# State-space, convolution and gated feed-forward layers over prompt and sample tokens

A Trainium2 kernel in Tile, and a series of changes to it. Each change is traced through the code, then its result is given.

The kernel keeps activations feature-major, with 1072 token columns in two halves of 536, and in `dense` multiplies in float32r with each operand split into a high and a low part, three matmuls per product. Weights stream through `weight`, which loads `raw`, rounds it on the scalar engine and forms the low part on the vector or GpSimd engine, with `WB = 3` buffers for each part. Nearly all activation tiles share one tag `s` of 64 slots, the residual stream `xres` holds sixteen of them to the end, and eight PSUM banks take the matmul outputs. Some feed-forward features run half by half, so that convolution and layer-norm generators, advanced by `tick()` and finished by `drain()`, can be issued between their matmuls. The framework orders all engines and DMAs from the recorded accesses of each tile.

## The inputs

The reference program's inputs, by name, type and shape:

~~~text
x_prompt: float32 [1, 1024, 1024]
x_sample: float32 [8, 4, 1024]
state_ssm_re: float32 [1, 8, 32, 64]
state_ssm_im: float32 [1, 8, 32, 64]
state_sconv: float32 [1, 8, 2, 512]
state_cconv: float32 [1, 8, 30, 1024]
state_ffn: float32 [2, 8, 2, 2816]
meta_tokens: float32 [16, 1024]
norm_mix: float32 [2, 1024]
norm_ffn: float32 [2, 1024]
norm_final: float32 [1024]
w_in_even: float32 [1, 1024, 2048]
ssm_lam_re: float32 [1, 32, 64]
ssm_lam_im: float32 [1, 32, 64]
ssm_log_dt: float32 [1, 32]
ssm_b_re: float32 [1, 32, 64, 16]
ssm_b_im: float32 [1, 32, 64, 16]
ssm_c_re: float32 [1, 32, 16, 64]
ssm_c_im: float32 [1, 32, 16, 64]
ssm_d: float32 [1, 512]
w_glu: float32 [1, 512, 512]
b_glu: float32 [1, 512]
w_sconv: float32 [1, 3, 512]
w_out_even: float32 [1, 1024, 1024]
w_conf_pw1: float32 [1, 1024, 2048]
b_conf_pw1: float32 [1, 2048]
w_conf_dw: float32 [1, 31, 1024]
conf_ln_g: float32 [1, 1024]
conf_ln_b: float32 [1, 1024]
w_conf_pw2: float32 [1, 1024, 1024]
b_conf_pw2: float32 [1, 1024]
w_ffn_up: float32 [2, 1024, 5632]
w_ffn_conv: float32 [2, 3, 2816]
w_ffn_down: float32 [2, 2816, 1024]
~~~

## The kernel

This version passes the check below.

~~~python
import math
from contextlib import ExitStack
import numpy as np
import concourse.bacc as bacc
import concourse.bass as bass
import concourse.tile as tile
from concourse import mybir
from concourse.bass_utils import run_bass_kernel_spmd
from concourse.masks import make_identity
F32 = mybir.dt.float32
F32R = mybir.dt.float32r
AF = mybir.ActivationFunctionType
ALU = mybir.AluOpType
PSUM = bass.MemoryType.PSUM
DRAM = bass.MemoryType.DRAM
P = 128
D = 1024
KT = D // P
NP_ = 1040
NS = 8
DS = 4
T = NP_ + NS * DS
HT = T // 2
HP1 = NP_ - HT
BLK = ((0, 272), (272, 264))
BOTH = (0, 1)
FF = 2816
FT = FF // P
Q = 8
NC = NP_ // Q
G = 32
GP = G // 2
ST = 64
SI = 16
UC = NC + 2 * NS
YC = NC + NS
APAD = 2 + NP_ + NS * 6
EPS = 1e-6
PI = math.pi
W31 = 30
MUL, ADD, SUB = ALU.mult, ALU.add, ALU.subtract
SPLIT0, SPLIT1 = 16, 16
NSLOT = 64
WB = 3
GS = 4
def grp(lo, hi, n):
    return [list(range(f, f + n)) for f in range(lo, hi, n)]
SHARED = (grp(0, FT - SPLIT0, 2), grp(SPLIT1, FT, 2))
HALVED = (grp(FT - SPLIT0, FT, GS), grp(0, SPLIT1, GS))
def build(nc, tc, ctx, a):
    sm = ctx.enter_context(tc.tile_pool(name="sm", bufs=1))
    sl = ctx.enter_context(tc.tile_pool(name="sl", bufs=1))
    wp = ctx.enter_context(tc.tile_pool(name="wp", bufs=3))
    ps = ctx.enter_context(tc.tile_pool(name="ps", bufs=8, space=PSUM))
    dr = ctx.enter_context(tc.tile_pool(name="dr", bufs=1, space=DRAM))
    V, A, PL, PE, SY = nc.vector, nc.scalar, nc.gpsimd, nc.tensor, nc.sync
    def slot(name, shape=None, dt=F32):
        shape = shape or [P, HT]
        assert math.prod(shape[1:]) <= 576
        t = sl.tile([P, 576], dt, tag="s", name=name, bufs=NSLOT)
        v = t[:shape[0], :math.prod(shape[1:])]
        if len(shape) > 2:
            n = " ".join(f"d{i}" for i in range(len(shape) - 1))
            v = v.rearrange(f"p ({n}) -> p {n}", **{f"d{i}": shape[i + 1] for i in range(len(shape) - 2)})
        return v
    def big(name, shape):
        n = math.prod(shape[1:])
        t = sl.tile([P, Q * UC], F32, tag="b", name=name, bufs=4)
        v = t[:shape[0], :n]
        if len(shape) > 2:
            n = " ".join(f"d{i}" for i in range(len(shape) - 1))
            v = v.rearrange(f"p ({n}) -> p {n}", **{f"d{i}": shape[i + 1] for i in range(len(shape) - 2)})
        return v
    def small(name, shape):
        return sm.tile(shape, F32, tag=name, name=name)
    def bank(name):
        return ps.tile([P, 512], F32, tag="ps", name=name)
    def load(name, shape):
        t = small(name, shape)
        SY.dma_start(t, a[name])
        return t
    def tt(o, x, y, op, e=V):
        e.tensor_tensor(o, x, y, op=op)
    def bc_(ap, n, shape):
        return ap.unsqueeze(n).to_broadcast(shape)
    state = dict(n=0, cyc=(V, PL))
    def weight(name, idx):
        raw = wp.tile([P, 1024], F32, tag="raw", name="raw", bufs=2)
        SY.dma_start(raw, a[name][idx])
        h = wp.tile([P, 1024], F32R, tag="wh", name="wh", bufs=WB)
        l = wp.tile([P, 1024], F32R, tag="wl", name="wl", bufs=WB)
        A.activation(h, raw, AF.Copy)
        e = state["cyc"][state["n"] % len(state["cyc"])]
        state["n"] += 1
        tt(l, raw, h.bitcast(F32), SUB, e)
        return h, l
    def dense(pairs, halves=BOTH):
        banks = {(hf, b): bank("mm") for hf in halves for b in range(2)}
        n = len(pairs)
        for k, (wh, wl, x) in enumerate(pairs):
            for i in range(3):
                for hf in halves:
                    xx = x[hf][1 if i == 1 else 0]
                    for b, (t0, n_) in enumerate(BLK):
                        PE.matmul(banks[hf, b][:, :n_], wl if i == 2 else wh, xx[:, t0:t0 + n_],
                                  start=(k == 0 and i == 0), stop=(k == n - 1 and i == 2))
        return banks
    def wslice(w, k):
        return w[0][:, k * P:(k + 1) * P], w[1][:, k * P:(k + 1) * P]
    def full_k(w, xs, halves=BOTH):
        return dense([wslice(w, k) + (xs[k],) for k in range(KT)], halves)
    def split(src, name, scale=None, eng=V):
        h = slot(name + "h", dt=F32R)
        l = slot(name + "l", dt=F32R)
        if scale is None:
            A.activation(h, src, AF.Copy)
            tt(l, src, h.bitcast(F32), SUB, eng)
        else:
            A.activation(h, src, AF.Copy, scale=scale)
            V.scalar_tensor_tensor(l, src, scale, h.bitcast(F32), op0=MUL, op1=SUB)
        return h, l
    def evac(dst, banks, hf, rs):
        for b, (t0, n) in enumerate(BLK):
            tt(dst[:, t0:t0 + n], banks[hf, b][:, :n], rs[hf][:, t0:t0 + n], MUL)
    ident = small("ident", [P, P])
    make_identity(nc, ident)
    ones = small("ones", [P, P])
    PL.memset(ones, 1.0 / D)
    eps = small("eps", [P, 1])
    PL.memset(eps, EPS)
    hpi = small("hpi", [P, 1])
    PL.memset(hpi, PI / 2)
    gam = load("gam", [P, 5, KT])
    def tick():
        for f in state.get("fill", ()):
            f[2] += f[1]
            while f[2] >= 1:
                f[2] -= 1
                next(f[0], None)
    def fill(*gens):
        state["fill"] = [[g, r, 0.0] for g, r in gens]
    def drain():
        for f in state.pop("fill", ()):
            for _ in f[0]:
                pass
    class Norm:
        def __init__(self):
            self.acc = {}
        def add(self, x, hf, eng=PL):
            sq = slot("sq")
            A.activation(sq, x, AF.Square)
            if hf not in self.acc:
                self.acc[hf] = sq
            else:
                tt(self.acc[hf], self.acc[hf], sq, ADD, eng)
        def rstd(self, hf):
            r = slot("rstd")
            for t0, n in BLK:
                b = bank("nrm")
                PE.matmul(b[:, :n], ones, self.acc[hf][:, t0:t0 + n], start=True, stop=True)
                A.activation(r[:, t0:t0 + n], b[:, :n], AF.Sqrt, bias=eps)
                V.reciprocal(r[:, t0:t0 + n], r[:, t0:t0 + n])
            return r
    w0 = weight("w_in", 0)
    xs = []
    nm = Norm()
    xraw = []
    for k in range(KT):
        xh = [slot("x") for _ in BOTH]
        for hf in BOTH:
            A.dma_start(xh[hf], a["x"][:, k, hf * HT:(hf + 1) * HT])
        xs.append([split(xh[hf], "xn", gam[:, 0, k:k + 1]) for hf in BOTH])
        xraw.append(xh)
    for k in range(KT):
        for hf in BOTH:
            nm.add(xraw[k][hf], hf, (V, PL)[hf])
    rstd = [nm.rstd(hf) for hf in BOTH]
    pk = slot("pk", [P, 36, GP])
    npk = [0]
    def carve(n):
        npk[0] += n
        return pk[:, npk[0] - n:npk[0]]
    lpk = carve(3)
    SY.dma_start(lpk, a["lpk"])
    lre, lim, ldt = [lpk[:, i] for i in range(3)]
    bcb, bcc = slot("bcb", [P, 2, GP, SI]), slot("bcc", [P, 2, GP, SI])
    SY.dma_start(bcb, a["bc"][:, 0:2])
    SY.dma_start(bcc, a["bc"][:, 2:4])
    dmat = load("dmat", [32, GP])
    dmask = load("dmask", [32, SI])
    h0 = load("h0", [P, 2, GP, NS])
    dt, are, aim, mag, rho, kk, aab = [carve(1)[:, 0] for _ in range(7)]
    A.activation(dt, ldt, AF.Exp)
    tt(are, lre, dt, MUL)
    tt(aim, lim, dt, MUL)
    A.activation(mag, are, AF.Exp)
    A.activation(rho, are, AF.Exp, scale=float(Q))
    MAGIC = 12582912.0
    V.tensor_scalar(kk, aim, 1.0 / (2 * PI), MAGIC, op0=MUL, op1=ADD)
    V.tensor_scalar(kk, kk, MAGIC, None, op0=SUB)
    c1 = 6.28125
    c2 = float(np.float32(np.round((2 * PI - c1) * 2 ** 20) / 2 ** 20))
    c3 = 2 * PI - c1 - c2
    for c in (c1, c2, c3):
        V.scalar_tensor_tensor(aim, kk, -c, aim, op0=MUL, op1=ADD)
    V.tensor_scalar(aim, aim, 3.1415925, -3.1415925, op0=ALU.min, op1=ALU.max)
    V.scalar_tensor_tensor(aab, aim, -1.0, aim, op0=MUL, op1=ALU.max)
    cs = carve(2)
    A.activation(cs[:, 1], aim, AF.Sin)
    A.activation(cs[:, 0], aab, AF.Sin, bias=hpi, scale=-1.0)
    t1, t2 = carve(4), carve(4)
    pk2 = slot("pk2", [P, 36, GP])
    pw = [pk2[:, 0:9], pk2[:, 9:18]]
    npw = pk2[:, 18:27]
    e2s = slot("e2", [P, 8, 2, GP])
    V.memset(pw[0][:, 0], 1.0)
    V.memset(pw[1][:, 0], 0.0)
    tt(pw[0][:, 1], mag, cs[:, 0], MUL)
    tt(pw[1][:, 1], mag, cs[:, 1], MUL)
    for n in (1, 2, 4):
        br, bi = [bc_(pw[c][:, n], 1, [P, n, GP]) for c in range(2)]
        ar, ai = pw[0][:, 1:1 + n], pw[1][:, 1:1 + n]
        tt(t1[:, :n], ar, br, MUL)
        tt(t2[:, :n], ai, bi, MUL)
        tt(pw[0][:, 1 + n:1 + 2 * n], t1[:, :n], t2[:, :n], SUB)
        tt(t1[:, :n], ar, bi, MUL)
        tt(t2[:, :n], ai, br, MUL)
        tt(pw[1][:, 1 + n:1 + 2 * n], t1[:, :n], t2[:, :n], ADD)
    V.tensor_scalar(npw, pw[1], -1.0, None, op0=MUL)
    def csquare(o, i):
        tt(t1[:, 0:2], i, i, MUL)
        tt(t1[:, 2], t1[:, 0], t1[:, 1], SUB)
        V.scalar_tensor_tensor(t1[:, 3], i[:, 0], 2.0, i[:, 1], op0=MUL, op1=MUL)
        tt(t2[:, 0:2], t1[:, 2:4], t1[:, 2:4], MUL)
        tt(t2[:, 2], t2[:, 0], t2[:, 1], ADD)
        V.tensor_scalar(t2[:, 3], t2[:, 2], -0.5, 1.5, op0=MUL, op1=ADD)
        tt(o, t1[:, 2:4], bc_(t2[:, 3], 1, [P, 2, GP]), MUL)
    cs2, cs4 = carve(2), carve(2)
    csquare(cs2, cs)
    csquare(cs4, cs2)
    csquare(e2s[:, 0], cs4)
    for i in range(1, 8):
        csquare(e2s[:, i], e2s[:, i - 1])
    nre = carve(1)[:, 0]
    V.tensor_scalar(nre, pw[0][:, 1], 1.0, None, op0=SUB)
    nim = pw[1][:, 1]
    tt(t1[:, 0], lre, lre, MUL)
    tt(t1[:, 1], lim, lim, MUL)
    tt(t1[:, 0], t1[:, 0], t1[:, 1], ADD)
    V.reciprocal(t1[:, 0], t1[:, 0])
    ff = carve(2)
    tt(t1[:, 1], nre, lre, MUL)
    tt(t1[:, 2], nim, lim, MUL)
    tt(t1[:, 1], t1[:, 1], t1[:, 2], ADD)
    tt(ff[:, 0], t1[:, 1], t1[:, 0], MUL)
    tt(t1[:, 1], nim, lre, MUL)
    tt(t1[:, 2], nre, lim, MUL)
    tt(t1[:, 1], t1[:, 1], t1[:, 2], SUB)
    tt(ff[:, 1], t1[:, 1], t1[:, 0], MUL)
    bb, bt = slot("bb", [P, 2, GP, SI]), slot("bt", [P, 2, GP, SI])
    fr, fi = [bc_(ff[:, c], 2, [P, GP, SI]) for c in range(2)]
    tt(bt[:, 0], bcb[:, 0], fr, MUL)
    tt(bt[:, 1], bcb[:, 1], fi, MUL)
    tt(bb[:, 0], bt[:, 0], bt[:, 1], SUB)
    tt(bt[:, 0], bcb[:, 1], fr, MUL)
    tt(bt[:, 1], bcb[:, 0], fi, MUL)
    tt(bb[:, 1], bt[:, 0], bt[:, 1], ADD)
    bd = [slot("bd", [P, GP, 2 * SI]) for _ in range(2)]
    for c in range(2):
        PL.memset(bd[c], 0.0)
        for g2 in range(2):
            hp = slice(g2 * ST, (g2 + 1) * ST)
            V.tensor_copy(bd[c][hp, :, g2 * SI:(g2 + 1) * SI], bb[hp, c])
    dm = small("dm", [32, GP, SI])
    tt(dm, bc_(dmat, 2, [32, GP, SI]), bc_(dmask, 1, [32, GP, SI]), MUL)
    pst = small("pst", [P, 2, GP])
    sst = small("sst", [P, 2, GP, NS])
    def s5_const(q):
        g0 = 4 * q
        gs = slice(g0, g0 + 4)
        x1, x2 = slot("x1", [P, 4, 9, SI]), slot("x2", [P, 4, 9, SI])
        vb = [slot("vb", [P, 4, Q, SI]) for _ in range(2)]
        pr, pi = [bc_(pw[c][:, 0:8, gs].rearrange("p n g -> p g n"), 3, [P, 4, Q, SI]) for c in range(2)]
        br, bi = [bc_(bb[:, c, gs], 2, [P, 4, Q, SI]) for c in range(2)]
        y1, y2 = x1[:, :, 0:8], x2[:, :, 0:8]
        tt(y1, pr, br, MUL)
        tt(y2, pi, bi, MUL)
        tt(vb[0], y1, y2, SUB)
        tt(y1, pr, bi, MUL)
        tt(y2, pi, br, MUL)
        tt(vb[1], y1, y2, ADD)
        ws = [slot("ws", [P, 4, P]) for _ in range(2)]
        for c in range(2):
            b = bank("tr")
            for g in range(4):
                PE.transpose(b[:, g * P:(g + 1) * P], vb[c][:, g].rearrange("p r i -> p (r i)"), ident)
            A.activation(ws[c].rearrange("p g m -> p (g m)"), b, AF.Copy)
        oc = [slot("oc", [P, 4, 9, SI]) for _ in range(2)]
        pr, pi, ni = [bc_(t[:, :, gs].rearrange("p n g -> p g n"), 3, [P, 4, 9, SI]) for t in (pw[0], pw[1], npw)]
        cr, ci = [bc_(bcc[:, c, gs], 2, [P, 4, 9, SI]) for c in range(2)]
        tt(x1, pr, cr, MUL)
        tt(x2, pi, ci, MUL)
        tt(oc[0], x1, x2, SUB)
        tt(x1, pr, ci, MUL)
        tt(x2, ni, cr, MUL)
        tt(oc[1], x2, x1, SUB)
        kp = big("kp", [32, 4, 240])
        PL.memset(kp[:, :, 0:112], 0.0)
        b = bank("kt")
        for g in range(4):
            for c in range(2):
                PE.matmul(b[0:32, g * P:(g + 1) * P], bd[c][:, g0 + g],
                          oc[c][:, g, 0:8].rearrange("p n o -> p (n o)"), start=(c == 0), stop=(c == 1))
        V.tensor_copy(kp[:, :, 112:240], b[0:32].rearrange("p (g n) -> p g n", g=4))
        tt(kp[:, :, 112:128], kp[:, :, 112:128], dm[:, gs], ADD)
        tm = big("tm", [P, 8, P])
        for r in range(Q):
            for g2 in range(2):
                SY.dma_start(tm[r * SI:(r + 1) * SI, g2:8:2], kp[g2 * SI:(g2 + 1) * SI, :, SI * r:SI * r + P])
        et = [slot("et", [P, 4, NC]) for _ in range(2)]
        V.memset(et[0][:, :, 0:1], 1.0)
        V.memset(et[1][:, :, 0:1], 0.0)
        n, i = 1, 0
        x1, x2 = [t.rearrange("p a b c -> p a (b c)") for t in (x1, x2)]
        while n < NC:
            m = min(n, NC - n)
            wr, wi = [bc_(e2s[:, i, c, gs], 2, [P, 4, m]) for c in range(2)]
            er, ei = et[0][:, :, 0:m], et[1][:, :, 0:m]
            y1, y2 = x1[:, :, 0:m], x2[:, :, 0:m]
            tt(y1, er, wr, MUL)
            tt(y2, ei, wi, MUL)
            tt(et[0][:, :, n:n + m], y1, y2, SUB)
            tt(y1, er, wi, MUL)
            tt(y2, ei, wr, MUL)
            tt(et[1][:, :, n:n + m], y1, y2, ADD)
            n, i = n + m, i + 1
        return ws, oc, tm, et
    du = [dr.tile([P, Q, UC], F32, tag=f"du{q}", name=f"du{q}") for q in range(4)]
    dy = [dr.tile([P, 8, YC], F32, tag=f"dy{q}", name=f"dy{q}") for q in range(4)]
    db = [dr.tile([P, T], F32, tag=f"db{q}", name=f"db{q}") for q in range(4)]
    def cj(t, hf, b):
        t0, n = BLK[b]
        n = min(n, (HT if hf == 0 else HP1) - t0)
        return t[:, t0:t0 + n].rearrange("p (c j) -> p c j", j=Q), (hf * HT + t0) // Q, n // Q
    def sj(t, o=HP1):
        return t[:, o:o + NS * DS].rearrange("p (s j) -> p s j", j=DS)
    SB = HP1 - BLK[1][0]
    def u_tile(q, w):
        banks = full_k(w, xs)
        up = big("up", [P, Q, UC])
        PL.memset(up[:, 0:4, 0:NS], 0.0)
        PL.memset(up[:, 4:8, NS + NC:], 0.0)
        for hf in BOTH:
            for b in range(2):
                r, c0, n = cj(rstd[hf], hf, b)
                tt(up[:, :, NS + c0:NS + c0 + n].rearrange("p j c -> p c j"),
                   banks[hf, b][:, :n * Q].rearrange("p (c j) -> p c j", j=Q), r, MUL)
        s, rs = sj(banks[1, 1], SB), sj(rstd[1])
        tt(up[:, 4:8, 0:NS].rearrange("p j c -> p c j"), s, rs, MUL)
        tt(up[:, 0:4, NS + NC:].rearrange("p j c -> p c j"), s, rs, MUL)
        SY.dma_start(du[q], up)
        u = big("u", [P, 8, UC])
        for r in range(Q):
            SY.dma_start(u[r * SI:(r + 1) * SI], du[q][:, Q - 1 - r].rearrange("(g i) c -> i g c", i=SI))
        return u
    def s5_main(q, u, cst):
        ws, oc, tm, et = cst
        gs = slice(4 * q, 4 * q + 4)
        s = [slot("ss", [P, 4, YC]) for _ in range(2)]
        for c in range(2):
            for gg in range(2):
                b = bank("s")
                bv = b[:, :2 * YC].rearrange("p (g n) -> p g n", g=2)
                for g in range(2):
                    for g2 in range(2):
                        gp = 2 * gg + g
                        PE.matmul(bv[g2 * ST:(g2 + 1) * ST, g], ws[c][:, gp, g2 * ST:(g2 + 1) * ST],
                                  u[:, 2 * gp + g2, 0:YC], start=True, stop=True)
                A.activation(s[c][:, 2 * gg:2 * gg + 2], bv, AF.Copy)
        sp = [t[:, :, NS:] for t in s]
        x1 = [slot("xa", [P, 4, NC]) for _ in range(2)]
        x2 = [slot("xb", [P, 4, NC]) for _ in range(2)]
        er, ei = et
        tt(x1[0], er, sp[0], MUL)
        tt(x1[1], er, sp[1], MUL)
        tt(x2[0], ei, sp[1], MUL)
        tt(x2[1], ei, sp[0], MUL)
        tt(x1[0], x1[0], x2[0], ADD)
        tt(x1[1], x1[1], x2[1], SUB)
        hp = [slot("hp", [P, 4, YC]) for _ in range(2)]
        for c in range(2):
            for g in range(4):
                V.tensor_tensor_scan(x2[c][:, g], rho[:, 4 * q + g:4 * q + g + 1].to_broadcast([P, NC]),
                                     x1[c][:, g], 0.0, op0=MUL, op1=ADD)
        tt(x1[0], er, x2[0], MUL)
        tt(x1[1], ei, x2[1], MUL)
        tt(hp[0][:, :, 1:1 + NC], x1[0], x1[1], SUB)
        tt(x1[0], er, x2[1], MUL)
        tt(x1[1], ei, x2[0], MUL)
        tt(hp[1][:, :, 1:1 + NC], x1[0], x1[1], ADD)
        for c in range(2):
            PL.memset(hp[c][:, :, 0:1], 0.0)
            PL.tensor_copy(pst[:, c, gs].unsqueeze(2), hp[c][:, :, NC:NC + 1])
            PL.tensor_copy(hp[c][:, :, NC:], h0[:, c, gs])
        p4r, p4i = [bc_(pw[c][:, 4, gs], 2, [P, 4, NS]) for c in range(2)]
        hr, hi = h0[:, 0, gs], h0[:, 1, gs]
        y1, y2 = x1[0][:, :, 0:NS], x1[1][:, :, 0:NS]
        tt(y1, p4r, hr, MUL)
        tt(y2, p4i, hi, MUL)
        tt(y1, y1, y2, SUB)
        tt(sst[:, 0, gs], y1, s[0][:, :, 0:NS], ADD)
        tt(y1, p4r, hi, MUL)
        tt(y2, p4i, hr, MUL)
        tt(y1, y1, y2, ADD)
        tt(sst[:, 1, gs], y1, s[1][:, :, 0:NS], ADD)
        for gg in range(2):
            y = slot("y", [P, 4, YC])
            for g2 in range(2):
                hs = slice(g2 * ST, (g2 + 1) * ST)
                b = bank("y")
                bv = b[:, :2 * YC].rearrange("p (g n) -> p g n", g=2)
                for i in range(2):
                    gp = 2 * gg + i
                    PE.matmul(bv[:, i], tm[:, 2 * gp + g2], u[:, 2 * gp + g2, NS:], start=True, stop=False)
                    for c in range(2):
                        PE.matmul(bv[:, i], oc[c][hs, gp, 1:9].rearrange("p n o -> p (n o)"), hp[c][hs, gp],
                                  start=False, stop=(c == 1))
                A.activation(y[:, g2:4:2], bv, AF.Gelu_apprx_tanh)
            SY.dma_start(dy[q][:, 4 * gg:4 * gg + 4], y)
    def conv3(dst, src, w, n):
        A.activation(dst[:, :n], src[:, 0:n], AF.Copy, scale=w[:, 0:1])
        for k in (1, 2):
            V.scalar_tensor_tensor(dst[:, :n], src[:, k:k + n], w[:, k:k + 1], dst[:, :n], op0=MUL, op1=ADD)
    def s6(t, n):
        return t[:, n:n + 6 * NS].rearrange("p (s j) -> p s j", j=6)
    def last2(t, n):
        return t[:, n - 6:n + 6 * NS].rearrange("p (s j) -> p s j", j=6)[:, :, 4:6]
    scin = load("sconv_in", [P, 4, NS, 2])
    scw = load("w_sconv", [P, 4, 3])
    scout = small("scout", [P, 4, NS + 1, 2])
    def z_tile(i):
        banks = full_k(weight("w_in", 4 + i), xs)
        xb = [slot("xb") for _ in BOTH]
        for hf in BOTH:
            evac(xb[hf], banks, hf, rstd)
        banks = full_k(weight("w_in", 12 + i), xs)
        gc = [slot("gc") for _ in BOTH]
        for hf in BOTH:
            evac(gc[hf], banks, hf, rstd)
        tp = big("tp", [P, APAD])
        PL.memset(tp[:, 0:2], 0.0)
        PL.tensor_copy(s6(tp, 2 + NP_)[:, :, 0:2], scin[:, i])
        tt(tp[:, 2:2 + HT], xb[0], gc[0], MUL)
        tt(tp[:, 2 + HT:2 + NP_], xb[1][:, :HP1], gc[1][:, :HP1], MUL)
        tt(s6(tp, 2 + NP_)[:, :, 2:6], sj(xb[1]), sj(gc[1]), MUL)
        PL.tensor_copy(scout[:, i], last2(tp, 2 + NP_))
        c = big("c", [P, APAD])
        conv3(c, tp, scw[:, i], APAD - 2)
        banks = full_k(weight("w_in", 8 + i), xs)
        gb = [slot("gb") for _ in BOTH]
        for hf in BOTH:
            evac(gb[hf], banks, hf, rstd)
        tt(gb[0], gb[0], c[:, :HT], MUL)
        tt(gb[1][:, :HP1], gb[1][:, :HP1], c[:, HT:NP_], MUL)
        tt(sj(gb[1]), sj(gb[1]), s6(c, 2 + NP_)[:, :, 0:4], MUL)
        for hf in BOTH:
            SY.dma_start(db[i][:, hf * HT:(hf + 1) * HT], gb[hf])
    us, csts = [u_tile(0, w0)], [s5_const(0)]
    for i in range(4):
        if i < 3:
            us.append(u_tile(i + 1, weight("w_in", i + 1)))
        s5_main(i, us[i], csts[i])
        if i < 3:
            csts.append(s5_const(i + 1))
        z_tile(i)
    SY.dma_start(a["o_pst"], pst)
    SY.dma_start(a["o_sst"], sst)
    SY.dma_start(a["o_sconv"], scout)
    ybs = []
    for i in range(4):
        r = []
        for hf in BOTH:
            yb = slot("yb")
            SY.dma_start(yb, db[i][:, hf * HT:(hf + 1) * HT])
            r.append(split(yb, "ybs"))
        ybs.append(r)
    bglu = load("b_glu", [P, 4])
    def views(yt, t, hf):
        c0, n = (0, HT // Q) if hf == 0 else (HT // Q, HP1 // Q)
        r = []
        for jh in range(2):
            o = t[:, :n * Q].rearrange("p (c j) -> p c j", j=Q)[:, :, 4 * jh:4 * jh + 4]
            r.append((yt[jh][:, :, c0:c0 + n].rearrange("p j c -> p c j"), o))
        if hf == 1:
            r.append((yt[0][:, :, NC:].rearrange("p j s -> p s j"), sj(t)))
        return r
    yat, yal = [], []
    for q in range(4):
        yt = []
        for jh in range(2):
            ya = slot("ya", [P, 4, YC])
            for j in range(4):
                jj = 4 * jh + j
                SY.dma_start(ya[:, j], dy[q][jj * SI:(jj + 1) * SI].rearrange("o g c -> g o c"))
            yt.append(ya)
        r = []
        for hf in BOTH:
            h, l = slot("yah", dt=F32R), slot("yal", dt=F32R)
            for src, o in views(yt, h, hf):
                A.activation(o, src, AF.Copy)
            for (src, o), (_, hh) in zip(views(yt, l, hf), views(yt, h, hf)):
                tt(o, src, hh.bitcast(F32), SUB)
            r.append((h, l))
        yat.append(yt)
        yal.append(r)
    yfs = []
    for m2 in range(2):
        w = weight("w_glu", m2)
        for m in range(2):
            mi = 2 * m2 + m
            banks = dense([wslice(w, m * 4 + k) + (yal[k],) for k in range(4)])
            r = []
            for hf in BOTH:
                sg = slot("sg")
                for b, (t0, n) in enumerate(BLK):
                    A.activation(sg[:, t0:t0 + n], banks[hf, b][:, :n], AF.Sigmoid, bias=bglu[:, mi:mi + 1])
                for src, o in views(yat[mi], sg, hf):
                    tt(o, src, o, MUL)
                r.append(split(sg, "yf"))
            yfs.append(r)
    def residual(get_pairs, done, xres, halves=BOTH, bias=None):
        for m in range(KT):
            banks = dense(get_pairs(m), halves)
            for hf in halves:
                x = xres[m][hf]
                for b, (t0, n) in enumerate(BLK):
                    if bias is None:
                        tt(x[:, t0:t0 + n], banks[hf, b][:, :n], x[:, t0:t0 + n], ADD)
                    else:
                        V.scalar_tensor_tensor(x[:, t0:t0 + n], banks[hf, b][:, :n], bias[:, m:m + 1],
                                               x[:, t0:t0 + n], op0=ADD, op1=ADD)
                if done:
                    done(m, x, hf)
            tick()
    def next_norm(gi):
        nm = Norm()
        xs = [[None, None] for _ in range(KT)]
        def done(m, x, hf):
            xs[m][hf] = split(x, "xn", gam[:, gi, m:m + 1])
            nm.add(x, hf)
        return nm, xs, done
    xres = []
    for m in range(KT):
        r = []
        for hf in BOTH:
            x = slot("xr")
            SY.dma_start(x, a["x"][:, m, hf * HT:(hf + 1) * HT])
            r.append(x)
        xres.append(r)
    nm, xs0, done = next_norm(2)
    kmap = ybs + yfs
    def pairs_out(m):
        w = weight("w_out", m)
        return [wslice(w, k) + (kmap[k],) for k in range(KT)]
    residual(pairs_out, done, xres)
    rs0 = [nm.rstd(hf) for hf in BOTH]
    class FFN:
        def __init__(self, layer, xs, rs):
            self.layer, self.xs, self.rs = layer, xs, rs
            self.fw = sm.tile([P, FT, 3], F32, tag="fw", name="fw")
            SY.dma_start(self.fw, a["w_fconv"][layer])
            self.fin = sm.tile([P, FT, NS, 2], F32, tag="fin", name="fin")
            SY.dma_start(self.fin, a["ffn_in"][layer])
            self.fout = sm.tile([P, FT, NS + 1, 2], F32, tag="fout", name="fout")
            self.carry = sm.tile([P, FT, 2], F32, tag="carry", name="carry")
        def up(self, f, halves):
            rs, fw = self.rs, self.fw[:, f]
            banks = full_k(weight("w_up", (self.layer * FT + f) * 2), self.xs, halves)
            ap = big("ap", [P, APAD])
            first = halves[0] == 0
            if first:
                PL.memset(ap[:, 0:2], 0.0)
            else:
                PL.tensor_copy(ap[:, 0:2], self.carry[:, f])
            o = 2
            for hf in halves:
                for b, (t0, n) in enumerate(BLK):
                    n = min(n, (HT if hf == 0 else HP1) - t0)
                    tt(ap[:, o:o + n], banks[hf, b][:, :n], rs[hf][:, t0:t0 + n], MUL)
                    o += n
            n = o - 2
            if 1 in halves:
                PL.tensor_copy(s6(ap, o)[:, :, 0:2], self.fin[:, f])
                tt(s6(ap, o)[:, :, 2:6], sj(banks[1, 1], SB), sj(rs[1]), MUL)
                PL.tensor_copy(self.fout[:, f], last2(ap, o))
                n = o - 2 + 6 * NS
            else:
                PL.tensor_copy(self.carry[:, f], ap[:, HT:HT + 2])
            c = big("c", [P, APAD])
            conv3(c, ap, fw, n)
            tick()
            s = {}
            p = 0
            for hf in halves:
                s[hf] = slot("s")
                m = HT if hf == 0 else HP1
                A.activation(s[hf][:, :m], c[:, p:p + m], AF.Silu)
                p += m
                if hf == 1:
                    A.activation(sj(s[1]), s6(c, p + 2)[:, :, 0:4], AF.Silu)
                tt(s[hf], s[hf], rs[hf], MUL, PL)
            banks = full_k(weight("w_up", (self.layer * FT + f) * 2 + 1), self.xs, halves)
            r = {}
            for hf in halves:
                for b, (t0, n) in enumerate(BLK):
                    tt(s[hf][:, t0:t0 + n], banks[hf, b][:, :n], s[hf][:, t0:t0 + n], MUL)
                r[hf] = split(s[hf], "h")
            tick()
            return r
        def down(self, fs, hs, halves, done):
            n, cur = len(fs), {}
            def get(m):
                u, r = divmod(m * n, KT)
                if u not in cur:
                    cur[u] = weight("w_down", self.layer * FT + fs[0] + u)
                return [wslice(cur[u], r + i) + (hs[i],) for i in range(n)]
            residual(get, done, xres, halves)
        def run(self, groups, halves, done=None):
            hs = [self.up(f, halves) for f in groups[0]]
            for i, fs in enumerate(groups):
                more = i + 1 < len(groups)
                nxt = [self.up(groups[i + 1][0], halves)] if more else []
                self.down(fs, hs, halves, None if more else done)
                if more:
                    nxt += [self.up(f, halves) for f in groups[i + 1][1:]]
                hs = nxt
        def finish(self):
            SY.dma_start(a["o_ffn"][self.layer], self.fout)
    f0 = FFN(0, xs0, rs0)
    nm1, xs1, done1 = next_norm(1)
    rs1 = [None, None]
    f0.run(SHARED[0], BOTH)
    gl = HALVED[0]
    f0.run(gl, (0,), done1)
    rs1[0] = nm1.rstd(0)
    bp1 = load("b_pw1", [P, 2, KT])
    cw = load("w_dw", [P, KT, 31])
    lng, lnb = load("ln_g", [P, KT]), load("ln_b", [P, KT])
    bp2 = load("b_pw2", [P, KT])
    vps = [[None, None] for _ in range(KT)]
    vss = [None] * KT
    vcar = small("vcar", [P, KT, W31])
    def pw1(hf):
        for i in range(KT):
            banks = full_k(weight("w_pw1", KT + i), xs1, (hf,))
            sg = slot("sg")
            evac(sg, banks, hf, rs1)
            A.activation(sg, sg, AF.Sigmoid, bias=bp1[:, 1, i:i + 1])
            banks = full_k(weight("w_pw1", i), xs1, (hf,))
            aa = slot("aa")
            evac(aa, banks, hf, rs1)
            n = HT if hf == 0 else HP1
            vp = slot("vp", [P, W31 + n])
            vps[i][hf] = vp
            if hf == 0:
                PL.memset(vp[:, 0:W31], 0.0)
            else:
                PL.tensor_copy(vp[:, 0:W31], vcar[:, i])
            b = bp1[:, 0, i:i + 1]
            V.scalar_tensor_tensor(vp[:, W31:], aa[:, :n], b, sg[:, :n], op0=ADD, op1=MUL)
            if hf == 0:
                PL.tensor_copy(vcar[:, i], vp[:, HT:])
            else:
                if i % 2 == 0:
                    vss[i:i + 2] = [v for v in [slot("vs", [P, 2, NS, W31 + DS])] for _ in range(2)]
                vs = vss[i] = vss[i][:, i % 2]
                SY.dma_start(vs[:, :, 0:W31], a["cconv_in"][:, i])
                V.scalar_tensor_tensor(vs[:, :, W31:], sj(aa), b, sj(sg), op0=ADD, op1=MUL)
                SY.dma_start(a["o_cp"][:, i], vp[:, HP1:])
                SY.dma_start(a["o_cs"][:, i], vs[:, :, DS:])
    def conv_tile(i, hf, cts, on_pool):
        c = slot("cv")
        cts[i] = c
        n = HT if hf == 0 else HP1
        vp = vps[i][hf]
        for k in range(31):
            w = cw[:, i, k:k + 1]
            if on_pool:
                t = c if k == 0 else slot("cp")
                A.activation(t[:, :n], vp[:, k:k + n], AF.Copy, scale=w)
                if k:
                    tt(c[:, :n], c[:, :n], t[:, :n], ADD, PL)
            elif k == 0:
                V.tensor_scalar(c[:, :n], vp[:, 0:n], w, None, op0=MUL)
            else:
                V.scalar_tensor_tensor(c[:, :n], vp[:, k:k + n], w, c[:, :n], op0=MUL, op1=ADD)
            yield
        if hf == 1:
            for s0 in (0, 4):
                win = slot("win", [P, 4, DS, 31])
                for j in range(DS):
                    tt(win[:, :, j], vss[i][:, s0:s0 + 4, j:j + 31], bc_(cw[:, i], 1, [P, 4, 31]), MUL,
                       V if on_pool else PL)
                V.tensor_reduce(sj(c)[:, s0:s0 + 4], win, axis=mybir.AxisListType.X, op=ADD)
            yield
    def conv31(hf, out):
        cts = [None] * KT
        own = ((0, 1, 3, 4, 6), (2, 5, 7))
        def chain(on_pool):
            for i in own[on_pool]:
                yield from conv_tile(i, hf, cts, on_pool)
        return cts, chain(0), chain(1)
    def lnorm(cts, out):
        def mean(ts):
            acc = slot("lacc")
            tt(acc, ts[0], ts[1], ADD, PL)
            for t in ts[2:]:
                tt(acc, acc, t, ADD, PL)
            r = []
            for t0, n in BLK:
                b = bank("mu")
                PE.matmul(b[:, :n], ones, acc[:, t0:t0 + n], start=True, stop=True)
                r.append(b)
            return r
        mu = mean(cts)
        mus = slot("mus")
        for b, (t0, n) in enumerate(BLK):
            A.activation(mus[:, t0:t0 + n], mu[b][:, :n], AF.Copy)
        acc = None
        for i in range(KT):
            tt(cts[i], cts[i], mus, SUB)
            sq = slot("sq")
            A.activation(sq, cts[i], AF.Square)
            if acc is None:
                acc = sq
            else:
                tt(acc, acc, sq, ADD, PL)
            yield
        lr = slot("lr")
        for t0, n in BLK:
            b = bank("va")
            PE.matmul(b[:, :n], ones, acc[:, t0:t0 + n], start=True, stop=True)
            A.activation(lr[:, t0:t0 + n], b[:, :n], AF.Sqrt, bias=eps)
            V.reciprocal(lr[:, t0:t0 + n], lr[:, t0:t0 + n])
        for i in range(KT):
            tt(cts[i], cts[i], lr, MUL, PL)
            A.activation(cts[i], cts[i], AF.Silu, scale=lng[:, i:i + 1], bias=lnb[:, i:i + 1])
            out.append(cts[i])
            yield
    def pw2(hf, ct, done):
        cs = [split(c, "cs") for c in ct]
        def pairs_pw2(m):
            w = weight("w_pw2", m)
            return [wslice(w, k) + ({hf: cs[k]},) for k in range(KT)]
        residual(pairs_pw2, done, xres, (hf,), bp2)
    pw1(0)
    csA, csB = [], []
    def convs(hf, out, ticks):
        cts, gv, gp = conv31(hf, out)
        def both():
            yield from gv
            for _ in gp:
                pass
            yield from lnorm(cts, out)
        fill((both(), 190 / ticks), (gp, 115 / ticks))
    convs(0, csA, SPLIT0 * 4)
    f0.run(gl, (1,), done1)
    rs1[1] = nm1.rstd(1)
    f0.finish()
    drain()
    pw1(1)
    nm2, xs2, done2 = next_norm(3)
    pw2(0, csA, done2)
    rs2 = [nm2.rstd(0), None]
    f1 = FFN(1, xs2, rs2)
    gl = HALVED[1]
    convs(1, csB, SPLIT1 * 4)
    f1.run(gl, (0,))
    drain()
    pw2(1, csB, done2)
    rs2[1] = nm2.rstd(1)
    f1.run(gl, (1,))
    nm4 = Norm()
    f1.run(SHARED[1], BOTH, lambda m, x, hf: nm4.add(x, hf))
    f1.finish()
    for hf in BOTH:
        r = nm4.rstd(hf)
        for m in range(KT):
            x = xres[m][hf]
            V.scalar_tensor_tensor(x, x, gam[:, 4, m:m + 1], r, op0=MUL, op1=MUL)
            SY.dma_start(a["o_y"][:, m, hf * HT:(hf + 1) * HT], x)
def tiles(w):
    w = np.asarray(w)
    k, m = w.shape
    return np.ascontiguousarray(w.reshape(k // P, P, m // P, P).transpose(2, 1, 0, 3)).reshape(m // P, P, -1)
def pairs(v):
    v = np.asarray(v)
    v = v.reshape((G // 2, 2 * ST) + v.shape[2:])
    return np.ascontiguousarray(np.moveaxis(v, 1, 0))
_OUTS = {
    "o_y": (P, KT, T), "o_pst": (P, 2, G // 2), "o_sst": (P, 2, G // 2, NS), "o_sconv": (P, 4, NS + 1, 2),
    "o_cp": (P, KT, 30), "o_cs": (P, KT, NS, 30), "o_ffn": (2, P, FT, NS + 1, 2),
}
def layout(i):
    i = {k: np.asarray(v) for k, v in i.items()}
    d = {}
    x = np.concatenate([i["meta_tokens"], i["x_prompt"][0], i["x_sample"].reshape(-1, D)], 0)
    d["x"] = np.ascontiguousarray(x.T.reshape(KT, P, T).transpose(1, 0, 2))
    g = np.stack([i["norm_mix"][0], i["norm_mix"][1], i["norm_ffn"][0], i["norm_ffn"][1], i["norm_final"]])
    d["gam"] = np.ascontiguousarray(g.reshape(5, KT, P).transpose(2, 0, 1))
    d["lpk"] = np.ascontiguousarray(np.stack([
        pairs(i["ssm_lam_re"][0]), pairs(i["ssm_lam_im"][0]),
        pairs(np.repeat(i["ssm_log_dt"][0][:, None], ST, 1))], 1))
    d["bc"] = np.ascontiguousarray(np.stack([
        pairs(i["ssm_b_re"][0]), pairs(i["ssm_b_im"][0]),
        pairs(i["ssm_c_re"][0].transpose(0, 2, 1)), pairs(i["ssm_c_im"][0].transpose(0, 2, 1))], 1))
    d["dmat"] = np.ascontiguousarray(i["ssm_d"][0].reshape(G // 2, 32).T)
    d["dmask"] = np.tile(np.eye(SI, dtype=np.float32), (2, 1))
    d["h0"] = np.ascontiguousarray(np.stack([
        pairs(i["state_ssm_re"][0].transpose(1, 2, 0)), pairs(i["state_ssm_im"][0].transpose(1, 2, 0))], 1))
    d["w_in"] = tiles(i["w_in_even"][0])
    d["sconv_in"] = np.ascontiguousarray(i["state_sconv"][0].reshape(NS, 2, 4, P).transpose(3, 2, 0, 1))
    d["w_sconv"] = np.ascontiguousarray(i["w_sconv"][0].reshape(3, 4, P).transpose(2, 1, 0))
    d["w_glu"] = np.ascontiguousarray(tiles(i["w_glu"][0]).reshape(2, 2, P, 512).transpose(0, 2, 1, 3)).reshape(2, P, 1024)
    d["b_glu"] = np.ascontiguousarray(i["b_glu"][0].reshape(4, P).T)
    wo = i["w_out_even"][0]
    d["w_out"] = tiles(np.concatenate([wo[512:], wo[:512]], 0))
    wu = i["w_ffn_up"].reshape(2, KT, P, 2, FT, P).transpose(0, 4, 3, 2, 1, 5)
    d["w_up"] = np.ascontiguousarray(wu).reshape(2 * FT * 2, P, 1024)
    wd = i["w_ffn_down"].reshape(2, FT, P, KT, P)
    dn = np.empty((2, FT, P, 1024), wd.dtype)
    for l in range(2):
        for fs in SHARED[l] + HALVED[l]:
            n, f = len(fs), fs[0]
            u = wd[l, f:f + n].reshape(n, P, n, KT // n, P).transpose(2, 1, 3, 0, 4)
            dn[l, f:f + n] = u.reshape(n, P, 1024)
    d["w_down"] = dn.reshape(2 * FT, P, 1024)
    d["w_fconv"] = np.ascontiguousarray(i["w_ffn_conv"].reshape(2, 3, FT, P).transpose(0, 3, 2, 1))
    d["ffn_in"] = np.ascontiguousarray(i["state_ffn"].reshape(2, NS, 2, FT, P).transpose(0, 4, 3, 1, 2))
    d["w_pw1"] = tiles(i["w_conf_pw1"][0])
    d["b_pw1"] = np.ascontiguousarray(i["b_conf_pw1"][0].reshape(2, KT, P).transpose(2, 0, 1))
    d["w_dw"] = np.ascontiguousarray(i["w_conf_dw"][0].reshape(31, KT, P).transpose(2, 1, 0))
    for n, s in (("ln_g", "conf_ln_g"), ("ln_b", "conf_ln_b"), ("b_pw2", "b_conf_pw2")):
        d[n] = np.ascontiguousarray(i[s][0].reshape(KT, P).T)
    d["w_pw2"] = tiles(i["w_conf_pw2"][0])
    d["cconv_in"] = np.ascontiguousarray(i["state_cconv"][0].reshape(NS, 30, KT, P).transpose(3, 2, 0, 1))
    return d
def kernel(**inputs):
    d = layout(inputs)
    nc = bacc.Bacc("TRN2", target_bir_lowering=False, num_devices=1)
    a = {k: nc.dram_tensor(k, v.shape, mybir.dt.from_np(v.dtype), kind="ExternalInput").ap() for k, v in d.items()}
    for k, s in _OUTS.items():
        a[k] = nc.dram_tensor(k, s, F32, kind="ExternalOutput").ap()
    with tile.TileContext(nc) as tc, ExitStack() as ctx:
        build(nc, tc, ctx, a)
    r = run_bass_kernel_spmd(nc, [d], core_ids=[0]).results[0]
    y = r["o_y"].transpose(1, 0, 2).reshape(D, T).T
    y_p = np.ascontiguousarray(y[16:NP_])[None]
    y_s = np.ascontiguousarray(y[NP_:]).reshape(NS, DS, D)
    ps_ = r["o_pst"].transpose(1, 2, 0).reshape(2, 1, 1, G, ST)
    ss_ = r["o_sst"].transpose(1, 3, 2, 0).reshape(2, 1, NS, G, ST)
    sc = r["o_sconv"].transpose(2, 3, 1, 0).reshape(NS + 1, 2, 512)
    cp = r["o_cp"].transpose(2, 1, 0).reshape(1, 1, 30, D)
    cs = r["o_cs"].transpose(2, 3, 1, 0).reshape(1, NS, 30, D)
    fo = r["o_ffn"].transpose(0, 3, 4, 2, 1).reshape(2, NS + 1, 2, FF)
    c = np.ascontiguousarray
    return (y_p, y_s, c(ps_[0]), c(ps_[1]), c(sc[None, 0:1]), c(cp), c(fo[:, 0:1]),
            c(ss_[0]), c(ss_[1]), c(sc[None, 1:]), c(cs), c(fo[:, 1:]))
~~~

## The check

Each version is built for the chip and then run in the instruction-level simulator with its race detector on. The run must end, and the outputs must be finite and agree with the reference within bounds. A version can fail by a data race (a PSUM bank conflict among them), a semaphore race, a deadlock, NaN or inf, wrong values, a read of memory that it has not written, or a refusal by the build. The simulator fills memory that was never written with NaN and refuses most reads of bytes that still belong to an earlier tile. Tile gives a tile its slot at its first write; tiles of one tag take their slots in the order in which the code first writes them, while other ready work may be reordered; a deadlock over slots is found when the kernel is built.

## Change 1, to the kernel above

~~~diff
--- before.py
+++ after.py
@@ -762,8 +762,8 @@
             for _ in gp:
                 pass
             yield from lnorm(cts, out)
-        fill((both(), 190 / ticks), (gp, 115 / ticks))
-    convs(0, csA, SPLIT0 * 4)
+        fill((both(), 180 / ticks), (gp, 100 / ticks))
+    convs(0, csA, SPLIT0 * 8)
     f0.run(gl, (1,), done1)
     rs1[1] = nm1.rstd(1)
     f0.finish()
@@ -774,7 +774,7 @@
     rs2 = [nm2.rstd(0), None]
     f1 = FFN(1, xs2, rs2)
     gl = HALVED[1]
-    convs(1, csB, SPLIT1 * 4)
+    convs(1, csB, SPLIT1 * 8)
     f1.run(gl, (0,))
     drain()
     pw2(1, csB, done2)
~~~

The change paces the interleaved convolution and layer-norm generators over twice as many ticks, with step budgets of 180 and 100, so fewer of their steps are issued inside `f0.run` and `f1.run`. Two things are to be checked: whether `drain()` issues every remaining step before `pw2` reads `csA` or `csB`, and whether the `NSLOT` slots of tag `s` suffice when `vp` and `cv` tiles live longer.

`up` calls `tick()` twice and `residual` once per output tile, so sixteen features in four groups give 32 + 32 = 64 ticks per filled run. With `ticks` at 128 they issue 90 steps of `both()` and 50 of `gp`. On half 0 `both()` has 5 × 31 + 16 = 171 steps and `gp` has 93. `drain()` iterates `both()` to its end: the rest of `gv`, then `for _ in gp:`, then `lnorm` with its eight appends. One `drain()` stands before `pw2(0, csA, done2)` and one before `pw2(1, csB, done2)`, so both lists are full.

Slots go out in code order, so it is enough to count tiles still to be read in that order. During the first fill `xres` holds 16, half 1 of `xs0` 16, `rs0[1]` 1, a group's pairs with the next pair 10. A finished `cv` ends its `vp`, so eight convolution tiles hold 8 slots, 2 more for the two in progress and 1 for `cp`. That is 54. The second fill adds four `vs`, 58 of 64. In `drain()` the feed-forward tiles are gone, and the code after it is unchanged.

Verdict: it passes the check.

Result: the version passed the check.

## Change 2, to the kernel above

~~~diff
--- before.py
+++ after.py
@@ -139,7 +139,9 @@
                 next(f[0], None)
     def fill(*gens):
         state["fill"] = [[g, r, 0.0] for g, r in gens]
+        state["cyc"] = (V,)
     def drain():
+        state["cyc"] = (V, PL)
         for f in state.pop("fill", ()):
             for _ in f[0]:
                 pass
@@ -705,7 +707,7 @@
             yield
     def conv31(hf, out):
         cts = [None] * KT
-        own = ((0, 1, 3, 4, 6), (2, 5, 7))
+        own = ((0, 1, 3, 4, 6, 7), (2, 5))
         def chain(on_pool):
             for i in own[on_pool]:
                 yield from conv_tile(i, hf, cts, on_pool)
@@ -762,7 +764,7 @@
             for _ in gp:
                 pass
             yield from lnorm(cts, out)
-        fill((both(), 190 / ticks), (gp, 115 / ticks))
+        fill((both(), 230 / ticks), (gp, 75 / ticks))
     convs(0, csA, SPLIT0 * 4)
     f0.run(gl, (1,), done1)
     rs1[1] = nm1.rstd(1)
~~~

The change computes weight low parts on the vector engine alone while a fill is active, moves convolution tile 7 to the vector chain, and adjusts the pacing budgets. Two things are to be checked: whether `own` still gives every entry of `cts` one finished writer before `lnorm` reads it, and whether the `s` slots are released in an order that the new pacing of `both()` and `gp` can follow.

`own` now reads `((0, 1, 3, 4, 6, 7), (2, 5))`, which names each of 0 to 7 once. On half 0 `gv` has 6 × 31 = 186 steps and `gp` 62. The filled run makes 16 × 2 + 4 × 8 = 64 ticks, at 230/64 and 75/64 steps each. After 52 ticks `both()` has taken 186 steps and `gp` 60. The next step of `both()` leaves `gv`, exhausts `gp` in `for _ in gp:` and only then enters `lnorm`, so every `cts` entry is complete. Half 1 has 192 and 64 steps and takes the same path.

A tile's `vp` is last read at tap 30, so the eight convolution tiles hold 8 slots plus 2 in progress plus 1 `cp`. In `lnorm` no `vp` remains: eight `cts`, `mus`, `acc` and `sq` make 11 again. Beside them stand `xres` 16, one half of normalized pairs 16, one `rstd` and ten feed-forward tiles. That is 54 in code order, and 58 with the four `vs` of half 1, under 64.

Verdict: it passes the check.

Result: the version passed the check.

## Change 3, on top of change 1

~~~diff
--- before.py
+++ after.py
@@ -43,10 +43,6 @@
 NSLOT = 64
 WB = 3
 GS = 4
-def grp(lo, hi, n):
-    return [list(range(f, f + n)) for f in range(lo, hi, n)]
-SHARED = (grp(0, FT - SPLIT0, 2), grp(SPLIT1, FT, 2))
-HALVED = (grp(FT - SPLIT0, FT, GS), grp(0, SPLIT1, GS))
 def build(nc, tc, ctx, a):
     sm = ctx.enter_context(tc.tile_pool(name="sm", bufs=1))
     sl = ctx.enter_context(tc.tile_pool(name="sl", bufs=1))
@@ -618,13 +614,8 @@
             tick()
             return r
         def down(self, fs, hs, halves, done):
-            n, cur = len(fs), {}
-            def get(m):
-                u, r = divmod(m * n, KT)
-                if u not in cur:
-                    cur[u] = weight("w_down", self.layer * FT + fs[0] + u)
-                return [wslice(cur[u], r + i) + (hs[i],) for i in range(n)]
-            residual(get, done, xres, halves)
+            ws = [weight("w_down", self.layer * FT + f) for f in fs]
+            residual(lambda m: [wslice(w, m) + (h,) for w, h in zip(ws, hs)], done, xres, halves)
         def run(self, groups, halves, done=None):
             hs = [self.up(f, halves) for f in groups[0]]
             for i, fs in enumerate(groups):
@@ -636,11 +627,13 @@
                 hs = nxt
         def finish(self):
             SY.dma_start(a["o_ffn"][self.layer], self.fout)
+    def grp(lo, hi, n):
+        return [list(range(f, f + n)) for f in range(lo, hi, n)]
     f0 = FFN(0, xs0, rs0)
     nm1, xs1, done1 = next_norm(1)
     rs1 = [None, None]
-    f0.run(SHARED[0], BOTH)
-    gl = HALVED[0]
+    f0.run(grp(0, FT - SPLIT0, 2), BOTH)
+    gl = grp(FT - SPLIT0, FT, GS)
     f0.run(gl, (0,), done1)
     rs1[0] = nm1.rstd(0)
     bp1 = load("b_pw1", [P, 2, KT])
@@ -773,7 +766,7 @@
     pw2(0, csA, done2)
     rs2 = [nm2.rstd(0), None]
     f1 = FFN(1, xs2, rs2)
-    gl = HALVED[1]
+    gl = grp(0, SPLIT1, GS)
     convs(1, csB, SPLIT1 * 8)
     f1.run(gl, (0,))
     drain()
@@ -781,7 +774,7 @@
     rs2[1] = nm2.rstd(1)
     f1.run(gl, (1,))
     nm4 = Norm()
-    f1.run(SHARED[1], BOTH, lambda m, x, hf: nm4.add(x, hf))
+    f1.run(grp(SPLIT1, FT, 2), BOTH, lambda m, x, hf: nm4.add(x, hf))
     f1.finish()
     for hf in BOTH:
         r = nm4.rstd(hf)
@@ -827,14 +820,7 @@
     d["w_out"] = tiles(np.concatenate([wo[512:], wo[:512]], 0))
     wu = i["w_ffn_up"].reshape(2, KT, P, 2, FT, P).transpose(0, 4, 3, 2, 1, 5)
     d["w_up"] = np.ascontiguousarray(wu).reshape(2 * FT * 2, P, 1024)
-    wd = i["w_ffn_down"].reshape(2, FT, P, KT, P)
-    dn = np.empty((2, FT, P, 1024), wd.dtype)
-    for l in range(2):
-        for fs in SHARED[l] + HALVED[l]:
-            n, f = len(fs), fs[0]
-            u = wd[l, f:f + n].reshape(n, P, n, KT // n, P).transpose(2, 1, 3, 0, 4)
-            dn[l, f:f + n] = u.reshape(n, P, 1024)
-    d["w_down"] = dn.reshape(2 * FT, P, 1024)
+    d["w_down"] = np.ascontiguousarray(i["w_ffn_down"].reshape(2 * FT, P, 1024))
     d["w_fconv"] = np.ascontiguousarray(i["w_ffn_conv"].reshape(2, 3, FT, P).transpose(0, 3, 2, 1))
     d["ffn_in"] = np.ascontiguousarray(i["state_ffn"].reshape(2, NS, 2, FT, P).transpose(0, 4, 3, 1, 2))
     d["w_pw1"] = tiles(i["w_conf_pw1"][0])
~~~

The change stores `w_down` unpacked, makes `down` load one weight per feature tile of a group before its residual loop, and moves `grp` into `build`. Two things are to be checked: whether `wslice(w, m)` selects the block that the new `w_down` layout holds for output tile m, and whether the `WB` buffers of tags `wh` and `wl` can hold every weight in `ws` at once.

`d["w_down"]` is now `reshape(2 * FT, P, 1024)`, so row `self.layer * FT + f` holds the 128 features of tile f by all 1024 outputs. `wslice(w, m)` takes columns 128m to 128m + 127, which is output tile m, so the layout matches.

`ws` is complete before `residual` starts, and `dense` reads every entry of it at each m from 0 to 7. Groups of two fit in `WB = 3`. `grp(FT - SPLIT0, FT, GS)` gives groups of four. The fourth `A.activation(h, raw, AF.Copy)` needs a `wh` slot, and all three are held by the first three weights, whose last readers are the matmuls of m = 7.

Reordering cannot bring those matmuls forward. With one half, each m takes two `mm` banks, so m = 0 to 3 fill all eight. Each keeps its banks until the add that follows its fourth pair, which needs the fourth `wh`. Thus m = 4 gets no bank, m = 7 never runs, and no `wh` slot is freed. The circle is closed.

Verdict: it deadlocks.

Result: the version deadlocked.

~~~text
DeadlockException: Deadlock detected!
Tile fw_16339 (needed by I-16340, InstDMACopy from kernel.py::567) is waiting for a slot of tag 'fw' (without tag= or offset=, a tile's tag is its name) of pool 'sm' (bufs=1); all of that tag's slots are held by fw_4670.
Tile fin_16341 (needed by I-16342, InstDMACopy from kernel.py::569) is waiting for a slot of tag 'fin' (without tag= or offset=, a tile's tag is its name) of pool 'sm' (bufs=1); all of that tag's slots are held by fin_4672.
Tile wh_7614 (needed by I-7616, InstActivation from kernel.py::88) is waiting for a slot of tag 'wh' (without tag= or offset=, a tile's tag is its name) of pool 'wp' (bufs=3); all of that tag's slots are held by wh_7596, wh_7602, wh_7608.
[cut]
~~~

## Change 4, on top of change 1

~~~diff
--- before.py
+++ after.py
@@ -745,13 +745,12 @@
         for i in range(KT):
             tt(cts[i], cts[i], lr, MUL, PL)
             A.activation(cts[i], cts[i], AF.Silu, scale=lng[:, i:i + 1], bias=lnb[:, i:i + 1])
-            out.append(cts[i])
+            out.append(split(cts[i], "cs"))
             yield
-    def pw2(hf, ct, done):
-        cs = [split(c, "cs") for c in ct]
+    def pw2(hf, cs_, done):
         def pairs_pw2(m):
             w = weight("w_pw2", m)
-            return [wslice(w, k) + ({hf: cs[k]},) for k in range(KT)]
+            return [wslice(w, k) + ({hf: cs_[k]},) for k in range(KT)]
         residual(pairs_pw2, done, xres, (hf,), bp2)
     pw1(0)
     csA, csB = [], []
@@ -773,7 +772,7 @@
     pw2(0, csA, done2)
     rs2 = [nm2.rstd(0), None]
     f1 = FFN(1, xs2, rs2)
-    gl = HALVED[1]
+    gl = grp(0, SPLIT1, 4)
     convs(1, csB, SPLIT1 * 8)
     f1.run(gl, (0,))
     drain()
~~~

The change splits each normalized convolution tile inside `lnorm` instead of at the start of `pw2`, and builds one group list by calling `grp`. Two things are to be checked: whether the `s` slots can hold the high and low tiles in `csA` and `csB` until `pw2` reads them, and whether `grp(0, SPLIT1, 4)` yields the groups for which `layout` packed `w_down`.

`lnorm` now appends a high and a low tile per channel tile, so `csA` holds 16 slots from the first `drain()` to the last matmul of `pw2(0, csA, done2)`. Between them `pw1(1)` is fullest at i = 6: `xres` 16, half 1 of `xs1` 16, `csA` 16, `rs1[1]` 1, `vp` 7, `sg` and `aa` 2, `vs` 4. That is 62 of 64. At i = 7 the second `full_k` ends `xs1` before `aa` is written.

In `pw2(1, csB, done2)` stand `xres` 16, half 0 of `xs2` 16, `rs2[0]` 1 and `csB` 16, leaving 15. Through m = 5 `done2` uses 14. At m = 6 the `sq` must wait for a slot of `csB`. The last readers of `csB` are the m = 7 matmuls, which need a weight and two banks but no `s` slot, so they go ahead and free all sixteen.

`GS` is 4, so `grp(0, SPLIT1, 4)` evaluates the expression that forms `HALVED[1]`, and `layout` packs by that list: features 0 to 15 in fours.

Verdict: it passes the check.

Result: the version passed the check.

## Change 5, on top of change 1

~~~diff
--- before.py
+++ after.py
@@ -618,13 +618,8 @@
             tick()
             return r
         def down(self, fs, hs, halves, done):
-            n, cur = len(fs), {}
-            def get(m):
-                u, r = divmod(m * n, KT)
-                if u not in cur:
-                    cur[u] = weight("w_down", self.layer * FT + fs[0] + u)
-                return [wslice(cur[u], r + i) + (hs[i],) for i in range(n)]
-            residual(get, done, xres, halves)
+            ws = [weight("w_down", self.layer * FT + f) for f in fs]
+            residual(lambda m: [wslice(w, m) + (h,) for w, h in zip(ws, hs)], done, xres, halves)
         def run(self, groups, halves, done=None):
             hs = [self.up(f, halves) for f in groups[0]]
             for i, fs in enumerate(groups):
@@ -636,6 +631,8 @@
                 hs = nxt
         def finish(self):
             SY.dma_start(a["o_ffn"][self.layer], self.fout)
+    def grp(lo, hi, n):
+        return [list(range(f, f + n)) for f in range(lo, hi, n)]
     f0 = FFN(0, xs0, rs0)
     nm1, xs1, done1 = next_norm(1)
     rs1 = [None, None]
~~~

The change makes `down` load one weight per feature tile of the group before the residual loop and slice it by output tile, and adds a local `grp` to `build`. Two things are to be checked: whether the `wh` and `wl` buffers can hold all of `ws` for a group of `GS`, and whether `wslice(w, m)` matches the order in which `layout` writes `w_down`.

`WB = 3` gives the tags `wh` and `wl` three slots each. `ws` calls `weight` once per feature before `residual`, and every output tile m reads all of `ws`. For the pairs of `SHARED[0]` two slots suffice. For a group of `HALVED[0]` the fourth weight's `A.activation(h, raw, AF.Copy)` waits for a `wh` slot, and the three holders are read up to m = 7.

Running on one half, each m occupies two `mm` banks until its add, and that add needs the product with the fourth weight. Four output tiles take all eight banks, so m = 4 cannot start and m = 7 is never reached. The fourth weight waits for m = 7, m = 7 waits for banks, and the banks wait for the fourth weight.

The second place is broken too. `layout` still stores block 4j + i of unit u as feature i of output 2u + j, while `wslice(w, m)` takes block m of unit i. That would give wrong products, but values exist only in a run, and the slot circle stops the build first.

Verdict: it deadlocks.

Result: the version deadlocked.

~~~text
DeadlockException: Deadlock detected!
Tile fw_16339 (needed by I-16340, InstDMACopy from kernel.py::571) is waiting for a slot of tag 'fw' (without tag= or offset=, a tile's tag is its name) of pool 'sm' (bufs=1); all of that tag's slots are held by fw_4670.
Tile fin_16341 (needed by I-16342, InstDMACopy from kernel.py::573) is waiting for a slot of tag 'fin' (without tag= or offset=, a tile's tag is its name) of pool 'sm' (bufs=1); all of that tag's slots are held by fin_4672.
Tile wh_7614 (needed by I-7616, InstActivation from kernel.py::92) is waiting for a slot of tag 'wh' (without tag= or offset=, a tile's tag is its name) of pool 'wp' (bufs=3); all of that tag's slots are held by wh_7596, wh_7602, wh_7608.
[cut]
~~~

## Change 6, on top of change 1

~~~diff
--- before.py
+++ after.py
@@ -665,15 +665,12 @@
             if hf == 0:
                 PL.memset(vp[:, 0:W31], 0.0)
             else:
-                PL.tensor_copy(vp[:, 0:W31], vcar[:, i])
+                PL.tensor_copy(vp[:, 0:W31], vps[i][0][:, HT:HT + W31])
             b = bp1[:, 0, i:i + 1]
             V.scalar_tensor_tensor(vp[:, W31:], aa[:, :n], b, sg[:, :n], op0=ADD, op1=MUL)
-            if hf == 0:
-                PL.tensor_copy(vcar[:, i], vp[:, HT:])
-            else:
-                if i % 2 == 0:
-                    vss[i:i + 2] = [v for v in [slot("vs", [P, 2, NS, W31 + DS])] for _ in range(2)]
-                vs = vss[i] = vss[i][:, i % 2]
+            if hf == 1:
+                vs = slot("vs", [P, NS, W31 + DS])
+                vss[i] = vs
                 SY.dma_start(vs[:, :, 0:W31], a["cconv_in"][:, i])
                 V.scalar_tensor_tensor(vs[:, :, W31:], sj(aa), b, sj(sg), op0=ADD, op1=MUL)
                 SY.dma_start(a["o_cp"][:, i], vp[:, HP1:])
~~~

The change reads the convolution history for the second half directly from the first half's `vp` tile instead of `vcar`, and gives each `vs` its own slot. Two things are to be checked: whether `vps[i][0][:, HT:HT + W31]` still holds the first half's last columns when `pw1(1)` copies them, and whether the `s` slots suffice with those tiles kept and eight `vs` tiles allocated.

A half-0 `vp` has 30 + 536 = 566 columns, and `HT:HT + W31` is 536 to 566, its last thirty. They are written by `V.scalar_tensor_tensor(vp[:, W31:], ...)`, and `conv_tile` only reads them. `pw1(1)` stores its new tile in `vps[i][1]`, so `vps[i][0]` still names the old one, whose slot is released only after the new `PL.tensor_copy` has read it.

During the first fill, 90 and 50 steps start 3 + 2 `cv` tiles: `xres` 16, half 1 of `xs0` 16, `rs0[1]` 1, feed-forward 10, `vp` 8, `cv` 5 and `cp` 1 make 57. In `pw1(1)` at i = 6: `xres` 16, `xs1` 16, `rs1[1]` 1, `csA` 8, `vp` 8, `sg` and `aa` 2, `vs` 7 make 58.

`pw2(0, csA, done2)` is fullest at m = 6: `xres` 16, `vp` 8, `vs` 8, split `cs` 16, `xs2` 14, accumulator and `sq` 2, exactly 64. At m = 7 the matmuls end `cs` before the next split. The second fill reaches 16 + 16 + 1 + 10 + 8 + 11 = 62.

Verdict: it passes the check.

Result: the version passed the check.

## Change 7, on top of change 2

~~~diff
--- before.py
+++ after.py
@@ -39,7 +39,7 @@
 PI = math.pi
 W31 = 30
 MUL, ADD, SUB = ALU.mult, ALU.add, ALU.subtract
-SPLIT0, SPLIT1 = 16, 16
+SPLIT0, SPLIT1 = 20, 20
 NSLOT = 64
 WB = 3
 GS = 4
@@ -139,7 +139,7 @@
                 next(f[0], None)
     def fill(*gens):
         state["fill"] = [[g, r, 0.0] for g, r in gens]
-        state["cyc"] = (V,)
+        state["cyc"] = (V, PL)
     def drain():
         state["cyc"] = (V, PL)
         for f in state.pop("fill", ()):
~~~

The change raises `SPLIT0` and `SPLIT1` from 16 to 20, leaving two feature tiles per layer in the shared pass, and alternates weight splitting between both engines during a fill. Two things are to be checked: whether `SHARED` and `HALVED` still cover every feature tile once in groups that `layout` and `down` treat alike, and whether the `s` slots suffice under the new interleaving of convolution steps.

`SPLIT0` and `SPLIT1` are read by `SHARED`, by `HALVED` and by both calls of `convs`. For the first layer `SHARED` is [0, 1] and `HALVED` is five groups of four from 2 to 21. For the second, `HALVED` covers 0 to 19 and `SHARED` is [20, 21]. Each of the 22 features appears once. `layout` loops over these lists and `run` receives the same ones, so `get` computes rows and blocks from the n and f that packed them.

A filled run now makes 20 × 2 + 5 × 8 = 80 ticks, and `SPLIT0 * 4` is 80. On half 0, after 65 ticks `both()` has had 186 steps and `gp` 60 of 62. The next step exhausts `gp` before `lnorm`. In code order the fill holds `xres` 16, one half of normalized pairs 16, one `rstd`, ten feed-forward tiles and eleven convolution or `lnorm` tiles: 54, or 58 with four `vs`. A fifth group reuses slots that an earlier group released. `(V, PL)` changes only which engine subtracts two SBUF tiles.

Verdict: it passes the check.

Result: the version passed the check.

## Change 8, on top of change 7

~~~diff
--- before.py
+++ after.py
@@ -163,16 +163,15 @@
                 A.activation(r[:, t0:t0 + n], b[:, :n], AF.Sqrt, bias=eps)
                 V.reciprocal(r[:, t0:t0 + n], r[:, t0:t0 + n])
             return r
-    w0 = weight("w_in", 0)
     xs = []
     nm = Norm()
-    xraw = []
+    xraw = [[slot("x") for _ in BOTH] for _ in range(KT)]
     for k in range(KT):
-        xh = [slot("x") for _ in BOTH]
-        for hf in BOTH:
-            A.dma_start(xh[hf], a["x"][:, k, hf * HT:(hf + 1) * HT])
-        xs.append([split(xh[hf], "xn", gam[:, 0, k:k + 1]) for hf in BOTH])
-        xraw.append(xh)
+        for hf in BOTH:
+            A.dma_start(xraw[k][hf], a["x"][:, k, hf * HT:(hf + 1) * HT])
+    w0 = weight("w_in", 0)
+    for k in range(KT):
+        xs.append([split(xraw[k][hf], "xn", gam[:, 0, k:k + 1]) for hf in BOTH])
     for k in range(KT):
         for hf in BOTH:
             nm.add(xraw[k][hf], hf, (V, PL)[hf])
~~~

The change issues all sixteen loads of `x` first, then loads weight `w0`, and only afterwards splits the `x` tiles. Two things are to be checked: whether the `s` slots can hold all `xraw` tiles beside the `xn` pairs until `nm.add` has read them, and whether every `split` and `nm.add` waits for the load of its own `xraw[k][hf]`.

The first writes of tag `s` now come in this order: sixteen `x` tiles by `A.dma_start`, then 32 `xn` tiles from sixteen calls of `split`, then the `sq` tiles of `nm.add`. Before the first `sq`, 16 + 32 = 48 slots are taken. Each `nm.add` writes one `sq` and is the last reader of one `x`. The first `sq` of each half stays as accumulator and the others end with their add, so the count reaches 49 of 64. `w0` lies in pool `wp` and takes no `s` slot.

Several of the sixteen loads may be in flight together. The Trainium skill, "DMA: Bandwidth & Descriptors", states that completion is not FIFO per issuing engine and that only a DMA's full count shows its data landed. Here nothing rests on queue order. `split` reads `xraw[k][hf]` in its activation and its `V.scalar_tensor_tensor`, and `nm.add` in its `AF.Square`. Each is recorded as a read after the DMA write of that very tile, so the generated wait is on that load's completion.

Verdict: it passes the check.

Result: the version passed the check.
